# A change to a kernel

A Trainium2 kernel in Tile. Each change is traced through the code before it is run; then its result is given, and at the end why.

## The inputs

From the reference program:

~~~python
D_MODEL = 1024
BATCH = 1
SEQ = 512
DEPTH = 2
LRU_WIDTH = D_MODEL
LRU_BLOCKS = 16
LRU_BLOCK = LRU_WIDTH // LRU_BLOCKS
LRU_C = 8.0
CONV_WIDTH = 4
RET_HEADS = 4
RET_QK_DIM = D_MODEL // RET_HEADS
RET_V_DIM = D_MODEL // RET_HEADS
RET_CHUNK = 128
ROPE_BASE = 10000.0
EVEN_IN = 2 * LRU_WIDTH + RET_HEADS * (2 * RET_QK_DIM + 2 * RET_V_DIM)
EVEN_MIX = LRU_WIDTH + RET_HEADS * RET_V_DIM
SSM_INNER = 2 * D_MODEL
SSM_HEAD_DIM = 64
SSM_HEADS = SSM_INNER // SSM_HEAD_DIM
SSM_GROUPS = 4
SSM_STATE = 128
SSM_CHUNK = 128
SSM_CONV_DIM = SSM_INNER + 2 * SSM_GROUPS * SSM_STATE
SSM_IN = SSM_INNER + SSM_CONV_DIM + SSM_HEADS
PEER_HEADS = 8
PEER_KEYS = 128
PEER_EXPERTS = PEER_KEYS * PEER_KEYS
PEER_TOPK = 16
PEER_KEY_DIM = 128
PEER_TOKEN_BLOCK = 128
EPS = 1e-6
N_EVEN = (DEPTH + 1) // 2
N_ODD = DEPTH // 2
kernel_name = 'hybrid_lru_retention_ssd_peer'
~~~

The reference program's inputs, by name, type and shape:

~~~text
x: float32 [1, 512, 1024]
mix_norm: float32 [2, 1024]
ffn_norm: float32 [2, 1024]
final_norm: float32 [1024]
even_w_in: float32 [1, 1024, 6144]
lru_conv_w: float32 [1, 4, 1024]
lru_conv_b: float32 [1, 1024]
lru_w_a: float32 [1, 16, 64, 64]
lru_b_a: float32 [1, 1024]
lru_w_i: float32 [1, 16, 64, 64]
lru_b_i: float32 [1, 1024]
lru_lambda: float32 [1, 1024]
even_w_out: float32 [1, 2048, 1024]
ssm_w_in: float32 [1, 1024, 5152]
ssm_conv_w: float32 [1, 4, 3072]
ssm_conv_b: float32 [1, 3072]
ssm_dt_bias: float32 [1, 32]
ssm_a_log: float32 [1, 32]
ssm_d: float32 [1, 32]
ssm_norm: float32 [1, 2048]
ssm_w_out: float32 [1, 2048, 1024]
peer_w_q: float32 [2, 1024, 1024]
peer_sub_keys: float32 [2, 8, 2, 128, 64]
peer_u: float32 [2, 16384, 1024]
peer_v: float32 [2, 16384, 1024]
~~~

## The kernel

This version passes the check below. Parts that the changes do not touch are left out, as marked.

~~~python
# ... lines 1 to 3 stand in the diff
import concourse.bacc as bacc
import concourse.bass as bass
import concourse.tile as tile
from concourse import mybir
from concourse.bass_utils import run_bass_kernel_spmd
from concourse.masks import make_identity
F32 = mybir.dt.float32
BF = mybir.dt.bfloat16
I32 = mybir.dt.int32
U32 = mybir.dt.uint32
AF = mybir.ActivationFunctionType
OP = mybir.AluOpType
AX = mybir.AxisListType
PSUM = bass.MemoryType.PSUM
T = 512
NT = 4
D = 1024
KD = 8
EPS = 1e-6
HEADS = 8
TOPK = 16
NS = HEADS * TOPK
CAND = [16, 8, 5, 4, 3, 2, 2, 2, 1, 1, 1, 1, 1, 1, 1, 1]
NCAND = sum(CAND)
CAND8 = [8, 4, 2, 2, 1, 1, 1, 1]
NC8 = sum(CAND8)
NG = 1
# ... lines 31 to 39 stand in the diff
    nc.scalar.activation(hi, src, AF.Copy)
    return (lo_eng or nc.vector).tensor_tensor(lo, src, hi, op=OP.subtract)
def mm3(nc, out, pairs, start=True, stop=True):
    n = len(pairs)
    for i, ((ah, al), (bh, bl)) in enumerate(pairs):
        nc.tensor.matmul(out, ah, bh, start=start and i == 0, stop=False)
        nc.tensor.matmul(out, ah, bl, start=False, stop=False)
        nc.tensor.matmul(out, al, bh, start=False, stop=stop and i == n - 1)
# ... lines 48 to 54 stand in the diff
        nc = self.nc
        w = self.pool.tile([128, 1024], F32, tag="w32", name="w32", bufs=3)
        nc.sync.dma_start(w, self.drams.pop(0))
        hi = self.pool.tile([128, 1024], BF, tag="whi", name="whi", bufs=4)
# ... lines 59 to 65 stand in the diff
            self.emit()
        return tuple(p.rearrange("p (a b) -> p a b", a=a) for p in self.ready.pop(0))
def proj_t(nc, k, hT):
    w = k.W.next(KD)
    p = k.psum.tile([128, 512], F32, tag="mm", name="mm", bufs=3)
    mm3(nc, p, [((w[0][:, q], w[1][:, q]), (hT[0][:, q, :], hT[1][:, q, :])) for q in range(KD)])
    return p
def proj_rows(nc, k, hT):
    ps = [k.psum.tile([128, 512], F32, tag="acc", name="pr", bufs=4)[:, :256] for _ in range(NT)]
    for half in range(2):
        w = k.W.next(4)
        for i in range(NT):
            ts = slice(i * 128, (i + 1) * 128)
            mm3(nc, ps[i], [((hT[0][:, 4 * half + q, ts], hT[1][:, 4 * half + q, ts]), (w[0][:, q], w[1][:, q]))
                            for q in range(4)], start=half == 0, stop=half == 1)
    return ps
def norm_rows(nc, k, i, g, out):
    s = k.small.tile([128, 3], F32, tag="ss", name="ss", bufs=4)
    nc.scalar.activation(k.junk, k.x[i], AF.Square, accum_out=s[:, 0:1])
    nc.scalar.activation(s[:, 1:2], s[:, 0:1], AF.Sqrt, scale=1.0 / D, bias=k.eps)
    nc.vector.reciprocal(s[:, 2:3], s[:, 1:2])
    nc.vector.scalar_tensor_tensor(out, k.x[i], s[:, 2:3], g, op0=OP.mult, op1=OP.mult)
def norm_tile(nc, k, pool, i, g, hi, lo, keep=None, where=dict(tag="hrow", bufs=2)):
    h = keep
    if h is None:
        h = pool.tile([128, D], F32, name="hrow", **where)
    norm_rows(nc, k, i, g, h)
    for c in range(0, KD, 4):
        p = k.psum.tile([128, 4, 128], F32, tag="mm", name="tp", bufs=3)
        for q in range(4):
            nc.tensor.transpose(p[:, q, :], h[:, (c + q) * 128:(c + q + 1) * 128], k.ident)
        split(nc, p, hi[:, c:c + 4], lo[:, c:c + 4])
def gain(nc, pool, g_dram, where=dict(tag="gain", bufs=1)):
    g = pool.tile([128, D], F32, name="gain", **where)
    nc.sync.dma_start(g, g_dram.to_broadcast([128, D]))
    return g
def norm_all(nc, k, pool, one, g_dram):
    hi = one.tile([128, KD, T], BF, name="hhi")
    lo = one.tile([128, KD, T], BF, name="hlo")
    g = gain(nc, pool, g_dram)
    for i in range(NT):
        ts = slice(i * 128, (i + 1) * 128)
        norm_tile(nc, k, pool, i, g, hi[:, :, ts], lo[:, :, ts])
    return hi, lo
def softplus(nc, pool, x, n):
    def t(s):
        return pool.tile([128, n], F32, tag="sp" + s, name="sp" + s, bufs=1)
    e, s, s2, acc = t("e"), t("s"), t("s2"), pool.tile([128, n], F32, tag="spa", name="spa", bufs=2)
    nc.scalar.activation(e, x, AF.Abs)
    nc.scalar.activation(e, e, AF.Exp, scale=-1.0)
    nc.vector.tensor_scalar(s, e, 2.0, None, op0=OP.add)
    nc.vector.reciprocal(s, s)
    nc.vector.tensor_mul(s, s, e)
    nc.vector.tensor_mul(s2, s, s)
    nc.vector.tensor_scalar(acc, s2, 2.0 / 15, 2.0 / 13, op0=OP.mult, op1=OP.add)
    for c in (11, 9, 7, 5, 3, 1):
        nc.vector.tensor_mul(acc, acc, s2)
        nc.vector.tensor_scalar(acc, acc, 2.0 / c, None, op0=OP.add)
    nc.vector.tensor_mul(acc, acc, s)
    nc.vector.scalar_tensor_tensor(acc, x, 0.0, acc, op0=OP.max, op1=OP.add)
    return acc
def conv(nc, p, cols, out):
    nc.scalar.activation(out, p, AF.Identity, scale=cols[:, 3:4], bias=cols[:, 4:5])
    for s in (1, 2, 3):
        nc.vector.scalar_tensor_tensor(out[:, s:], p[:, :T - s], cols[:, 3 - s:4 - s], out[:, s:],
                                       op0=OP.mult, op1=OP.add)
def out_psum(k):
    return [[k.psum.tile([128, 512], F32, tag="acc", name="po", bufs=4) for _ in range(2)] for _ in range(2)]
def out_proj(nc, k, y, p, tiles, qs):
    for q in qs:
        w = k.W.next(2)
        for n, i in enumerate(tiles):
            ts = slice(i * 128, (i + 1) * 128)
            for c in range(2):
                mm3(nc, p[n][c], [((y[0][:, q, ts], y[1][:, q, ts]), (w[0][:, c], w[1][:, c]))],
                    start=q == 0, stop=q == 15)
def out_add(nc, k, p, tiles, scale=None):
    for n, i in enumerate(tiles):
        for c in range(2):
            xs = k.x[i][:, c * 512:(c + 1) * 512]
            if scale is None:
                nc.vector.tensor_add(xs, xs, p[n][c])
            else:
                nc.vector.scalar_tensor_tensor(xs, p[n][c], scale[i], xs, op0=OP.mult, op1=OP.add)
def layer0(tc, nc, k, A, mhi, mlo):
    with ExitStack() as es:
        work = es.enter_context(tc.tile_pool(name="work0", bufs=2, reuse_waits="tile"))
        one = es.enter_context(tc.tile_pool(name="one0", bufs=1, reuse_waits="tile"))
        cs = one.tile([128, 2, T], F32, name="cs")
        nc.sync.dma_start(cs, A["rope"])
        cols = one.tile([128, 8, 8], F32, name="cols")
        nc.sync.dma_start(cols, A["lru_cols"])
# ... lines 158 to 160 left out
        nc.vector.tensor_scalar(nl, cols[:, :, 7], -1.0, None, op0=OP.mult)
        sp = softplus(nc, one, nl, 8)
        sp2 = one.tile([128, 8], F32, name="sp2")
        nc.vector.tensor_scalar(sp2, sp, 2.0, None, op0=OP.mult)
        sp4 = one.tile([128, 8], F32, name="sp4")
        nc.vector.tensor_scalar(sp4, sp, -4.0, None, op0=OP.mult)
        hb = one.tile([128, 8, 2], F32, name="hb")
        nc.vector.tensor_scalar(hb, cols[:, :, 5:7], 0.5, None, op0=OP.mult)
        def tl(s, b=2):
            return work.tile([128, T], F32, tag=s, name=s, bufs=b)
        def lru(c, ga, xa):
            g = tl("g")
            g2 = tl("g2")
            nc.scalar.activation(g, ga, AF.Copy)
            nc.scalar.activation(g2, ga, AF.Square)
            nc.vector.scalar_tensor_tensor(g2, g2, 1.0 / 0.044715, g, op0=OP.add, op1=OP.mult)
            nc.scalar.activation(g2, g2, AF.Tanh, scale=0.044715 * math.sqrt(2 / math.pi))
            nc.vector.scalar_tensor_tensor(g, g2, 1.0, g, op0=OP.add, op1=OP.mult)
# ... lines 179 to 181 left out
            nc.sync.dma_start(gw, A["lru_gates"][c])
            pr = k.psum.tile([128, T], F32, tag="mm", name="mm", bufs=3)
            nc.tensor.matmul(pr, gw[:, 0, :], xc, start=True, stop=True)
            pi = k.psum.tile([128, T], F32, tag="mm", name="mm", bufs=3)
            nc.tensor.matmul(pi, gw[:, 1, :], xc, start=True, stop=True)
            tr, ti, th, ae = tl("tr", 1), tl("ti", 1), tl("th", 1), tl("ae", 1)
            nc.scalar.activation(tr, pr, AF.Tanh, scale=0.5, bias=hb[:, c, 0:1])
            nc.scalar.activation(ti, pi, AF.Tanh, scale=0.5, bias=hb[:, c, 1:2])
            nc.scalar.activation(th, tr, AF.Tanh, scale=sp2[:, c:c + 1], bias=sp2[:, c:c + 1])
            nc.scalar.activation(ae, tr, AF.Exp, scale=sp4[:, c:c + 1], bias=sp4[:, c:c + 1])
            nc.vector.scalar_tensor_tensor(xc, ti, 1.0, xc, op0=OP.add, op1=OP.mult)
            nc.vector.scalar_tensor_tensor(tr, ae, 1.0, th, op0=OP.add, op1=OP.mult)
# ... lines 194 to 212 left out
        def ret(h):
# ... lines 214 to 224 left out
                p = k.psum.tile([128, 512], F32, tag="mm", name="pS", bufs=3)[:, :n]
# ... lines 226 to 235 left out
                p = k.psum.tile([128, T], F32, tag="acc", name="py", bufs=4)
# ... lines 237 to 243 left out
            pm = k.psum.tile([128, T], F32, tag="mm", name="pm", bufs=3)
# ... lines 245 to 249 left out
            for e in range(2):
                pg = proj_t(nc, k, hT)
# ... lines 252 to 266 left out
def layer1(tc, nc, k, A, yhi, ylo):
    with ExitStack() as es:
        work = es.enter_context(tc.tile_pool(name="work1", bufs=2, reuse_waits="tile"))
        one = es.enter_context(tc.tile_pool(name="one1", bufs=1, reuse_waits="tile"))
# ... lines 271 to 291 left out
        def steps():
            s = Ctx()
            dx = one.tile([128, NT, 32], F32, name="dx")
            for i in range(NT):
                p = k.psum.tile([128, 512], F32, tag="mm", name="pd", bufs=3)[:, :32]
                ts = slice(i * 128, (i + 1) * 128)
# ... lines 298 to 303 left out
            pa = k.psum.tile([128, 512], F32, tag="mm", name="pa", bufs=3)[:, :NT * 32]
# ... lines 305 to 311 left out
        def core(g):
            xT = work.tile([128, 6, T], F32, tag="xT", name="xT", bufs=2)
            for c in range(6):
# ... lines 315 to 320 left out
                nc.vector.scalar_tensor_tensor(xT[:, c], t, 1.0, cv, op0=OP.add, op1=OP.mult)
            bch = work.tile([128, 2, T], BF, tag="bch", name="bch")
            bcl = work.tile([128, 2, T], BF, tag="bcl", name="bcl")
            split(nc, xT[:, 4:6], bch, bcl)
            sz = work.tile([128, NT, 512], F32, tag="sz", name="sz", bufs=2)
            for j in range(2):
                for i, p in enumerate(proj_rows(nc, k, hT)):
                    z = sz[:, i, j * 256:(j + 1) * 256]
                    nc.scalar.activation(z, p, AF.Tanh, scale=0.5)
                    nc.vector.scalar_tensor_tensor(z, z, 1.0, p, op0=OP.add, op1=OP.mult)
            for i in range(NT):
                chunk(g, i, xT, bch, bcl, sz)
        def chunk(g, i, xT, bch, bcl, sz):
            ts = slice(i * 128, (i + 1) * 128)
            hs = slice(g * 8, (g + 1) * 8)
            px = k.psum.tile([128, 4, 128], F32, tag="acc", name="px", bufs=4)
            for c in range(4):
                nc.tensor.transpose(px[:, c], xT[:, c, ts], k.ident)
            x = work.tile([128, 8, 64], F32, tag="xrow", name="xrow")
            nc.scalar.activation(x.rearrange("p a b -> p (a b)"), px.rearrange("p a b -> p (a b)"), AF.Copy)
            xd = work.tile([128, 8, 64], F32, tag="xd", name="xd", bufs=1)
            nc.vector.tensor_mul(xd, x, S.dt[:, i, hs, None].to_broadcast([128, 8, 64]))
            xh = work.tile([128, 8, 64], BF, tag="xh", name="xh")
            xl = work.tile([128, 8, 64], BF, tag="xl", name="xl")
            split(nc, xd, xh, xl)
            pc = k.psum.tile([128, 512], F32, tag="acc", name="pc", bufs=4)[:, :128]
            mm3(nc, pc, [((bch[:, 0, ts], bcl[:, 0, ts]), (bch[:, 1, ts], bcl[:, 1, ts]))])
            cb = work.tile([128, 128], F32, tag="cb", name="cb")
            nc.scalar.activation(cb, pc, AF.Copy)
            last = work.tile([128, 8], F32, tag="last", name="last")
            M = []
            for q in range(2):
                pq = k.psum.tile([128, 4, 128], F32, tag="mm", name="pq", bufs=3)
                nc.tensor.matmul(pq.rearrange("p a b -> p (a b)"), identb,
                                 far[:, None, :].to_broadcast([128, 4, 128]), start=True, stop=False)
                for j in range(4):
                    hh = g * 8 + q * 4 + j
                    nc.tensor.matmul(pq[:, j], S.a[:, i, hh:hh + 1].to_broadcast([128, 128]), tri,
                                     start=False, stop=j == 3)
                m = work.tile([128, 4, 128], F32, tag="m32", name="m32", bufs=1)
                for j in range(4):
                    hh = g * 8 + q * 4 + j
                    nc.scalar.activation(m[:, j], pq[:, j], AF.Exp, bias=S.na[:, i, hh:hh + 1])
                nc.vector.tensor_copy(last[:, q * 4:q * 4 + 4], pq[:, :, 127])
                nc.vector.tensor_mul(m, m, cb[:, None, :].to_broadcast([128, 4, 128]))
                mh = work.tile([128, 4, 128], BF, tag="mh", name="mh", bufs=3)
                ml = work.tile([128, 4, 128], BF, tag="ml", name="ml", bufs=3)
                split(nc, m, mh, ml)
                M.append((mh, ml))
            py = k.psum.tile([128, 8, 64], F32, tag="acc", name="py", bufs=4)
            for h in range(8):
                mh, ml = M[h // 4]
                mm3(nc, py[:, h], [((mh[:, h % 4], ml[:, h % 4]), (xh[:, h], xl[:, h]))])
            y = work.tile([128, 8, 64], F32, tag="y", name="y", bufs=1)
            nc.gpsimd.tensor_tensor(y, x, hp[:, 2, hs, None].to_broadcast([128, 8, 64]), op=OP.mult)
            nc.vector.tensor_add(y, y, py)
            if i:
                ph = work.tile([128, 8, 64], BF, tag="ph", name="ph", bufs=2)
                pl = work.tile([128, 8, 64], BF, tag="pl", name="pl", bufs=2)
                split(nc, prev[g], ph, pl)
                po = k.psum.tile([128, 8, 64], F32, tag="acc", name="po", bufs=4)
                mm3(nc, po.rearrange("p a b -> p (a b)"),
                    [((bch[:, 1, ts], bcl[:, 1, ts]),
                      (ph.rearrange("p a b -> p (a b)"), pl.rearrange("p a b -> p (a b)")))])
                yo = work.tile([128, 8, 64], F32, tag="xe", name="yo", bufs=2)
                nc.vector.tensor_mul(yo, po, S.ea[:, i, hs, None].to_broadcast([128, 8, 64]))
                nc.gpsimd.tensor_tensor(y, y, yo, op=OP.add)
            if i < NT - 1:
                pb = k.psum.tile([128, 512], F32, tag="acc", name="pb", bufs=4)[:, :128]
                nc.tensor.transpose(pb, xT[:, 4, ts], k.ident)
                bh = work.tile([128, 128], BF, tag="bh", name="bh")
                bl = work.tile([128, 128], BF, tag="bl", name="bl")
                split(nc, pb, bh, bl)
                ds = work.tile([128, 2, 8], F32, tag="ds", name="ds")
                nc.vector.tensor_add(ds[:, 0], last, S.na[:, i, hs])
                nc.scalar.activation(ds[:, 0], ds[:, 0], AF.Exp)
                xe = work.tile([128, 8, 64], F32, tag="xe", name="xe", bufs=2)
                nc.vector.tensor_mul(xe, xd, ds[:, 0, :, None].to_broadcast([128, 8, 64]))
                eh = work.tile([128, 8, 64], BF, tag="ph", name="eh", bufs=2)
                el = work.tile([128, 8, 64], BF, tag="pl", name="el", bufs=2)
                split(nc, xe, eh, el)
                pS = k.psum.tile([128, 8, 64], F32, tag="acc", name="pS", bufs=4)
                mm3(nc, pS.rearrange("p a b -> p (a b)"),
                    [((bh, bl), (eh.rearrange("p a b -> p (a b)"), el.rearrange("p a b -> p (a b)")))])
                if g not in prev:
                    st = prev[g] = work.tile([128, 8, 64], F32, tag="st", name="st")
                    nc.scalar.activation(st, pS, AF.Copy)
                else:
                    st = prev[g]
                    nc.scalar.activation(ds[:, 1], last, AF.Exp)
                    nc.vector.tensor_mul(st, st, ds[:, 1, :, None].to_broadcast([128, 8, 64]))
                    nc.vector.tensor_add(st, st, pS)
            yf = y.rearrange("p a b -> p (a b)")
            nc.vector.scalar_tensor_tensor(yf, yf, 0.5, sz[:, i], op0=OP.mult, op1=OP.mult)
            nc.scalar.activation(k.junk[:, :512], yf, AF.Square, accum_out=S.ss[:, i, g:g + 1])
            pt = k.psum.tile([128, 4, 128], F32, tag="acc", name="pt", bufs=4)
            for c in range(4):
                nc.tensor.transpose(pt[:, c], yf[:, c * 128:(c + 1) * 128], k.ident)
            for c in range(4):
                ch = 4 * g + c
                hi, lo = yhi[:, ch, ts], ylo[:, ch, ts]
                nc.scalar.activation(hi, pt[:, c], AF.Copy, scale=gn[:, ch:ch + 1])
                nc.vector.scalar_tensor_tensor(lo, pt[:, c], gn[:, ch:ch + 1], hi, op0=OP.mult, op1=OP.subtract)
        hT = norm_all(nc, k, work, one, A["mix_norm"][1:2])
        S = steps()
        for g in range(4):
            core(g)
        sc = []
        for i in range(NT):
            s = k.small.tile([128, 3], F32, tag="sst", name="sst", bufs=4)
            nc.vector.reduce_sum(s[:, 0:1], S.ss[:, i, :], axis=AX.X)
            nc.scalar.activation(s[:, 1:2], s[:, 0:1], AF.Sqrt, scale=1.0 / 2048, bias=k.eps)
            nc.vector.reciprocal(s[:, 2:3], s[:, 1:2])
            sc.append(s[:, 2:3])
    return sc
def layer(tc, nc, k, A, l):
    ut, vt = A["u"][l], A["v"][l]
    with ExitStack() as es:
        left = ExitStack()
        pr = es.enter_context(tc.tile_pool(name=f"ps_r{l}", bufs=1, space=PSUM, reuse_waits="tile"))
        k.psum = left.enter_context(tc.tile_pool(name=f"ps_m{l}", bufs=4, space=PSUM, reuse_waits="tile"))
        mix = left.enter_context(tc.tile_pool(name=f"mix{l}", bufs=1, reuse_waits="tile"))
        mhi = mix.tile([128, 16, T], BF, name="mhi")
        mlo = mix.tile([128, 16, T], BF, name="mlo")
        k.W.add([A["w0"][b] for b in range(48)] if l == 0 else [A["w1"][b] for b in range(40)])
        wo = [A[f"wo{l}"][b] for b in range(16)]
        k.W.share = 2
# ... lines 448 to 468 stand in the diff
        def dst(i):
            if i < ND:
                ts = slice(i * 128, (i + 1) * 128)
                HT[i] = hhi[:, :, ts], hlo[:, :, ts]
            else:
# ... lines 474 to 499 stand in the diff
            out_add(nc, k, p, (0, 1), scale)
# ... lines 501 to 542 stand in the diff
            o = 0
            for a in list(range(8)) + [8]:
                if a < 8:
                    n = CAND[a]
                    s1, s2 = top[:, :, 0, a:a + 1].to_broadcast([128, HEADS, n]), top[:, :, 1, :n]
                    i1, i2 = tf[:, :, 0, a:a + 1].to_broadcast([128, HEADS, n]), tf[:, :, 1, :n]
                else:
                    n = 8
                    s1, s2 = top[:, :, 0, 8:16], top[:, :, 1, 0:1].to_broadcast([128, HEADS, n])
                    i1, i2 = tf[:, :, 0, 8:16], tf[:, :, 1, 0:1].to_broadcast([128, HEADS, n])
# ... lines 553 to 567 stand in the diff
                if a < 4:
                    i1, i2 = tf[:, :, 0, a:a + 1].to_broadcast([128, HEADS, n]), tf[:, :, 1, :n]
                else:
# ... lines 571 to 593 stand in the diff
            eff = ef.rearrange("p h t -> p (h t)")
            gtf = gt.rearrange("p h t -> p (h t)")
            if i >= ND:
                idx[i] = one.tile([128, NS], I32, name=f"ix{i}")
                nc.vector.tensor_copy(idx[i], eff)
# ... lines 599 to 609 stand in the diff
            nc.tensor.transpose(pt[:, 0], e2[:, 1], k.ident)
            nc.tensor.transpose(pt[:, 1], e2[:, 0], k.ident)
# ... lines 612 to 725 stand in the diff
    with ExitStack() as es:
        const = es.enter_context(tc.tile_pool(name="const", bufs=1, reuse_waits="tile"))
        k.small = es.enter_context(tc.tile_pool(name="small", bufs=2, reuse_waits="tile"))
        k.W = Stream(nc, es.enter_context(tc.tile_pool(name="wst", bufs=1, reuse_waits="tile")))
        k.ident = const.tile([128, 128], F32, name="ident")
        make_identity(nc, k.ident)
        k.eps = const.tile([128, 1], F32, name="eps")
        nc.vector.memset(k.eps, EPS)
        k.junk = const.tile([128, D], BF, name="junk")
        k.x = []
        for i in range(NT):
            x = const.tile([128, D], F32, name=f"x{i}")
            nc.sync.dma_start(x, A["x"][i * 128:(i + 1) * 128, :])
            k.x.append(x)
        for l in range(2):
            layer(tc, nc, k, A, l)
        last = es.enter_context(tc.tile_pool(name="last", bufs=2, reuse_waits="tile"))
        g = last.tile([128, D], F32, tag="gain", name="gain", bufs=1)
        nc.sync.dma_start(g, A["final_norm"].to_broadcast([128, D]))
        for i in range(NT):
            h = last.tile([128, D], F32, tag="hrow", name="hrow", bufs=4)
            norm_rows(nc, k, i, g, h)
            nc.sync.dma_start(out[i * 128:(i + 1) * 128, :], h)
def cblocks(w):
    n = w.shape[1] // 128
    return w.reshape(KD, 128, n, 128).transpose(2, 1, 0, 3).reshape(n, 128, 1024)
def rblocks(w):
    k4, n = w.shape[0] // 512, w.shape[1] // 256
    return w.reshape(k4, 4, 128, n, 256).transpose(3, 0, 2, 1, 4).reshape(n * k4, 128, 1024)
def percol(a):
    return a.reshape(-1, 128).T
def arrays(i):
    i = {n: np.asarray(a) for n, a in i.items()}
# ... lines 759 to 765 left out
    wq, wk, wg = cblocks(w[:, 2048:3072]), cblocks(w[:, 3072:4096]), cblocks(w[:, 5120:])
    wv = rblocks(w[:, 4096:5120])
    order = []
    for g in range(4):
        s = slice(2 * g, 2 * g + 2)
        order += [np.stack([wx[s], wa[s]], axis=1).reshape(4, 128, 1024), wq[s], wk[s], wv[s], wg[s]]
# ... lines 772 to 776 left out
    for s, n in enumerate(("lru_w_a", "lru_w_i")):
# ... lines 778 to 784 left out
    for g in range(4):
        s, c = slice(g * 512, (g + 1) * 512), slice(g * 128, (g + 1) * 128)
        order += [cblocks(wx[:, s]), cblocks(wb[:, c]), cblocks(wc[:, c]), rblocks(wz[:, s])]
    d["w1"] = np.concatenate(order)
    d["w_dt"] = wdt.reshape(KD, 128, 32).transpose(1, 0, 2)
# ... lines 790 to 796 left out
    d["wq"] = np.stack([cblocks(i["peer_w_q"][l]) for l in range(2)])
    keys = np.zeros((2, 128, HEADS, 256), f)
# ... lines 799 to 801 left out
    for l in range(2):
        d[f"u{l}"], d[f"v{l}"] = i["peer_u"][l], i["peer_v"][l]
        d[f"ut{l}"] = i["peer_u"][l].reshape(KEYS, 128, KD, 128).transpose(0, 3, 2, 1).reshape(KEYS, 128, 1024)
# ... lines 805 to 814 left out
    d["cpos"] = np.concatenate([np.arange(NCAND)] + [starts[a] + np.arange(n) for a, n in enumerate(CAND8)]
                               ).astype(f).reshape(1, NCAND + NC8)
    d["iota"] = np.arange(128, dtype=f).reshape(1, 128)
    return {n: np.ascontiguousarray(a) for n, a in d.items()}
def kernel(**inputs):
    d = arrays(inputs)
    nc = bacc.Bacc("TRN2", target_bir_lowering=False, num_devices=1)
    A = {n: nc.dram_tensor(n + "_in", a.shape, mybir.dt.from_np(a.dtype), kind="ExternalInput").ap()
         for n, a in d.items()}
    for n in ("u", "v", "ut"):
        A[n] = [A[n + "0"], A[n + "1"]]
    out = nc.dram_tensor("out", (T, D), F32, kind="ExternalOutput").ap()
    with tile.TileContext(nc) as tc:
        program(tc, A, out)
    r = run_bass_kernel_spmd(nc, [{n + "_in": a for n, a in d.items()}], core_ids=[0])
    return r.results[0]["out"].reshape(1, T, D)
~~~

## The check

Each version is built for the chip and then run in the instruction-level simulator with its race detector on. The run must end, and the outputs must be finite and agree with the reference within bounds. A version can fail by a data race, a semaphore race, a deadlock, NaN or inf, wrong values, a read of memory that it has not written, or a refusal by the build. The simulator fills memory that was never written with NaN and refuses most reads of bytes that still belong to an earlier tile. Tile gives a tile its slot at its first write; tiles of one tag take their slots in the order in which the code first writes them, while other ready work may be reordered; a deadlock over slots is found when the kernel is built. The race detector takes semaphore waits and drains, with what follows from them, as order. Queue order serves between TensorE's matmuls and transposes, except in the row-tile case below; on another engine it does not order a compute instruction's write after an earlier compute instruction's read, whatever the distance. It also counts as data races, when nothing orders them, two engines on one PSUM bank and 32-partition quadrant, reads included; two matmuls from different row tiles of one tiling mode into one bank and quadrant; and two Pool instructions in which different Q7 cores both read or both write the same 16 partitions, the cores being counted from each operand's start partition. A wait on an engine's compute instruction covers its earlier compute instructions. Most reads of SBUF or PSUM bytes last written under another tensor's name are refused, padding included.

## Change 1, to the kernel above

~~~diff
--- before.py
+++ after.py
@@ -1,3 +1,4 @@
+import itertools
 import math
 from contextlib import ExitStack
 import numpy as np
@@ -31,9 +32,30 @@
 ND = NT - NG
 TD = ND * 128
 KEYS = 128
-PHASES = [22, 22, 21, 21, 21, 21]
+PHASES = [18, 22, 22, 22, 22, 22]
 MB = max(PHASES)
 GB = 16
+AHEAD = 12
+EARLY = 8
+LEAD = 6
+PACE = 1
+LATE = 8
+OUT1 = 6
+HEADS1 = 6
+UP1 = 4
+START = PHASES[0] - 1
+SPARE = MB - PHASES[0]
+FIRST = EARLY + AHEAD + SPARE
+def place(j):
+    if j < EARLY:
+        return 0
+    return 2 if EARLY + AHEAD <= j < FIRST else 1
+RUN = [0, FIRST]
+for b in range(1, KEYS):
+    kept = sum(place(j) == 1 for j in range(b, RUN[-1]))
+    RUN.append(min(KEYS, RUN[-1] + max(AHEAD + 1 - kept, 0)))
+assert RUN[-1] == KEYS and all(RUN[b + 1] > b for b in range(KEYS))
+SLACK = 10
 class Ctx:
     pass
 def split(nc, src, hi, lo, lo_eng=None):
@@ -48,7 +70,7 @@
 class Stream:
     def __init__(self, nc, pool, ahead=3):
         self.nc, self.pool, self.drams, self.ready, self.ahead = nc, pool, [], [], ahead
-        self.share, self.count = 0, 0
+        self.share, self.count, self.splits = 0, 0, []
     def add(self, drams):
         self.drams += drams
     def emit(self):
@@ -59,7 +81,7 @@
         lo = self.pool.tile([128, 1024], BF, tag="wlo", name="wlo", bufs=4)
         self.count += 1
         eng = nc.vector if self.share and self.count % self.share == 0 else nc.gpsimd
-        self.last = split(nc, w, hi, lo, eng)
+        self.splits.append(split(nc, w, hi, lo, eng))
         self.ready.append((hi, lo))
     def next(self, a):
         while len(self.ready) < self.ahead and self.drams:
@@ -448,21 +470,22 @@
         scale = (layer0, layer1)[l](tc, nc, k, A, mhi, mlo)
         k.lay = lay = es.enter_context(tc.tile_pool(name=f"lay{l}", bufs=2, side="right", reuse_waits="tile"))
         one = es.enter_context(tc.tile_pool(name=f"one_p{l}", bufs=1, side="right", reuse_waits="tile"))
+        late = ExitStack()
+        rt = late.enter_context(tc.tile_pool(name=f"rt{l}", bufs=2, side="right", reuse_waits="tile"))
         wq = [A["wq"][l, b] for b in range(8)]
-        k.W.add(wo + wo[:6] + wq + wo[6:] + wq)
+        k.W.add(wo + wo[:OUT1] + wq[:HEADS1] + wo[OUT1:] + wq[HEADS1:] + wq)
         hhi = one.tile([128, KD, TD], BF, name="hh")
         hlo = one.tile([128, KD, TD], BF, name="hl")
         hn = {}
         for i in range(ND, NT):
             hn[i] = one.tile([128, D], F32, name=f"hn{i}")
-        cpos = one.tile([128, NCAND + NC8, 8], BF, name="cpos")
-        cio = lay.tile([128, NCAND + NC8], F32, tag="cio", name="cio", bufs=1)
+        cpos = rt.tile([128, NCAND + NC8, 8], BF, tag="cpos", name="cpos", bufs=1)
+        cio = rt.tile([128, NCAND + NC8], F32, tag="cio", name="cio", bufs=1)
         nc.sync.dma_start(cio, A["cpos"].to_broadcast([128, NCAND + NC8]))
         nc.vector.tensor_copy(cpos, cio[:, :, None].to_broadcast([128, NCAND + NC8, 8]))
         i1T = one.tile([128, TD], BF, name="i1T")
         i2T = one.tile([128, TD], BF, name="i2T")
-        gh = one.tile([128, TD], BF, name="gh")
-        gl = one.tile([128, TD], BF, name="gl")
+        ghl = one.tile([128, 2, TD], BF, name="ghl")
         idx, gates = {}, {}
         SC = {}
         HT = {}
@@ -474,26 +497,24 @@
                 hx = lay.tile([128, 2, KD, 128], BF, tag="g", name="hx", bufs=7)
                 HT[i] = hx[:, 0], hx[:, 1]
             return HT[i]
+        def query(tiles, heads, pool, tag, bufs):
+            for i in tiles:
+                if i not in SC:
+                    SC[i] = lay.tile([128, HEADS, 128], F32, tag="g", name="qT", bufs=7)
+            hi, lo = HT[tiles[0]]
+            if len(tiles) > 1:
+                ts = slice(tiles[0] * 128, tiles[-1] * 128 + 128)
+                hi, lo = hhi[:, :, ts], hlo[:, :, ts]
+            for h in heads:
+                w = k.W.next(KD)
+                p = pool.tile([128, 512], F32, tag=tag, name="pq", bufs=bufs)
+                mm3(nc, p[:, :len(tiles) * 128], [((w[0][:, q], w[1][:, q]), (hi[:, q], lo[:, q])) for q in range(KD)])
+                for n, i in enumerate(tiles):
+                    nc.scalar.activation(SC[i][:, h], p[:, n * 128:(n + 1) * 128], AF.Copy)
         def tail():
             g = gain(nc, scratch, A["ffn_norm"][l:l + 1])
             def norm_ffn(i):
                 norm_tile(nc, k, scratch, i, g, *dst(i), hn.get(i))
-            def query(tiles):
-                for i in tiles:
-                    SC[i] = lay.tile([128, HEADS, 128], F32, tag="g", name="qT", bufs=7)
-                for h in range(HEADS):
-                    w = k.W.next(KD)
-                    p = k.psum.tile([128, 512], F32, tag="mm", name="pq", bufs=3)
-                    if tiles[-1] < ND:
-                        ts = slice(tiles[0] * 128, tiles[-1] * 128 + 128)
-                        mm3(nc, p[:, :len(tiles) * 128],
-                            [((w[0][:, q], w[1][:, q]), (hhi[:, q, ts], hlo[:, q, ts])) for q in range(KD)])
-                    for n, i in enumerate(tiles):
-                        hi, lo = HT[i]
-                        o = p[:, n * 128:(n + 1) * 128]
-                        if tiles[-1] >= ND:
-                            mm3(nc, o, [((w[0][:, q], w[1][:, q]), (hi[:, q], lo[:, q])) for q in range(KD)])
-                        nc.scalar.activation(SC[i][:, h], o, AF.Copy)
             y = (mhi, mlo)
             p = out_psum(k)
             out_proj(nc, k, y, p, (0, 1), range(16))
@@ -501,42 +522,53 @@
             norm_ffn(0)
             norm_ffn(1)
             p = out_psum(k)
-            out_proj(nc, k, y, p, (2, 3), range(6))
-            query([0, 1])
-            route(0)
-            route(1)
-            out_proj(nc, k, y, p, (2, 3), range(6, 16))
+            out_proj(nc, k, y, p, (2, 3), range(OUT1))
+            query([0, 1], range(HEADS1), k.psum, "mm", 3)
+            steps = [routing(0), routing(1)]
+            for st in steps:
+                for _ in itertools.islice(st, 2 * HEADS1):
+                    pass
+            out_proj(nc, k, y, p, (2, 3), range(OUT1, 16))
+            query([0, 1], range(HEADS1, HEADS), k.psum, "mm", 3)
             with tc.high_priority(offset=3000):
-                out_add(nc, k, p, (2, 3), scale)
+                out_add(nc, k, p[:1], (2,), scale)
                 norm_ffn(2)
-                norm_ffn(3)
-            query([2, 3])
+                out_add(nc, k, p[1:], (3,), scale)
+            query([2], range(HEADS), k.psum, "mm", 3)
+            for st in steps:
+                for _ in st:
+                    pass
+            norm_ffn(3)
         def route(i):
+            for _ in routing(i):
+                pass
+        def routing(i):
             wk = lay.tile([128, 1024], F32, tag="g", name="wk", bufs=7)
             top = wk[:, 0:256].rearrange("p (h q t) -> p h q t", h=HEADS, q=2)
             tf = wk[:, 256:512].rearrange("p (h q t) -> p h q t", h=HEADS, q=2)
             best = wk[:, 512:640].rearrange("p (h t) -> p h t", h=HEADS)
             ef = wk[:, 768:896].rearrange("p (h t) -> p h t", h=HEADS)
             gt = wk[:, 896:1024].rearrange("p (h t) -> p h t", h=HEADS)
-            pf = lay.tile([128, HEADS, TOPK], BF, tag="pf", name="pf")
-            ui = lay.tile([128, 384], U32, tag="ui", name="ui", bufs=1)
+            pf = rt.tile([128, HEADS, TOPK], BF, tag="pf", name="pf")
+            ui = rt.tile([128, 384], U32, tag="ui", name="ui", bufs=2)
             ti = ui[:, 0:256].rearrange("p (h q t) -> p h q t", h=HEADS, q=2)
             pos = ui[:, 256:384].rearrange("p (h t) -> p h t", h=HEADS)
             for h in range(HEADS):
-                key = lay.tile([128, 256], F32, tag="key", name="key")
+                key = rt.tile([128, 256], F32, tag="key", name="key")
                 nc.scalar.dma_start(key, A["keys"][l, h])
                 ps = pr.tile([128, 512], F32, tag="r", name="ps")[:, :256]
                 nc.tensor.matmul(ps, SC[i][:, h], key, start=True, stop=True)
-                sc = lay.tile([128, 2, 128], F32, tag="sc", name="sc", bufs=2)
+                sc = rt.tile([128, 2, 128], F32, tag="sc", name="sc", bufs=2)
                 nc.scalar.activation(sc.rearrange("p a b -> p (a b)"), ps, AF.Copy)
                 for p in range(2):
-                    s2 = lay.tile([128, 128], F32, tag="sc2", name="sc2")
+                    s2 = rt.tile([128, 128], F32, tag="sc2", name="sc2")
                     s = sc[:, p]
                     nc.vector.max(top[:, h, p, 0:8], s)
                     nc.vector.max_index(ti[:, h, p, 0:8], top[:, h, p, 0:8], s)
                     nc.vector.match_replace(s2, top[:, h, p, 0:8], s, -3.0e38)
                     nc.vector.max(top[:, h, p, 8:16], s2)
                     nc.vector.max_index(ti[:, h, p, 8:16], top[:, h, p, 8:16], s2)
+                    yield
             nc.vector.tensor_copy(tf, ti)
             cc = lay.tile([128, 2, HEADS, NCAND], F32, tag="g", name="cc", bufs=7)
             cand, ce = cc[:, 0], cc[:, 1]
@@ -553,15 +585,17 @@
                 nc.vector.tensor_tensor(cand[:, :, o:o + n], s1, s2, op=OP.add)
                 nc.vector.scalar_tensor_tensor(ce[:, :, o:o + n], i1, 128.0, i2, op0=OP.mult, op1=OP.add)
                 o += n
+            yield
             for h in range(HEADS):
-                c2 = lay.tile([128, NCAND], F32, tag="c2", name="c2")
+                c2 = rt.tile([128, NCAND], F32, tag="c2", name="c2")
                 nc.vector.max(best[:, h, 0:8], cand[:, h])
                 nc.vector.max_index(pos[:, h, 0:8], best[:, h, 0:8], cand[:, h])
                 nc.vector.match_replace(c2, best[:, h, 0:8], cand[:, h], -3.0e38)
                 nc.vector.max(best[:, h, 8:16], c2)
                 nc.vector.max_index(pos[:, h, 8:16], best[:, h, 8:16], c2)
+                yield
             nc.vector.tensor_copy(pf, pos)
-            c8 = lay.tile([128, HEADS, NC8], F32, tag="c8", name="c8", bufs=1)
+            c8 = rt.tile([128, HEADS, NC8], F32, tag="c8", name="c8", bufs=1)
             o = 0
             for a in range(5):
                 n = CAND8[a] if a < 4 else 4
@@ -571,23 +605,26 @@
                     i1, i2 = tf[:, :, 0, 4:8], tf[:, :, 1, 0:1].to_broadcast([128, HEADS, n])
                 nc.vector.scalar_tensor_tensor(c8[:, :, o:o + n], i1, 128.0, i2, op0=OP.mult, op1=OP.add)
                 o += n
+            yield
             for j0, h0, nh in ((0, 0, 8), (8, 0, 4), (8, 4, 4)):
                 n = NCAND if j0 else NC8
                 src = (ce if j0 else c8)[:, h0:h0 + nh, :, None].to_broadcast([128, nh, n, 8])
                 at = cpos[:, None, :n] if j0 else cpos[:, None, NCAND:]
-                eq = lay.tile([128, 4 * NCAND * 8], BF, tag="eq", name="eq", bufs=1)[:, :nh * n * 8]
+                eq = rt.tile([128, 4 * NCAND * 8], BF, tag="eq", name="eq", bufs=1)[:, :nh * n * 8]
                 eq = eq.rearrange("p (h c j) -> p h c j", h=nh, c=n)
                 nc.vector.tensor_tensor(eq, at.to_broadcast([128, nh, n, 8]),
                                         pf[:, h0:h0 + nh, None, j0:j0 + 8].to_broadcast([128, nh, n, 8]),
                                         op=OP.is_equal)
-                em = lay.tile([128, 4 * NCAND * 8], F32, tag="em", name="em", bufs=1)[:, :nh * n * 8]
+                yield
+                em = rt.tile([128, 4 * NCAND * 8], F32, tag="em", name="em", bufs=1)[:, :nh * n * 8]
                 em = em.rearrange("p (h c j) -> p h c j", h=nh, c=n)
                 nc.vector.tensor_tensor(em, eq, src, op=OP.mult)
                 nc.vector.tensor_reduce(ef[:, h0:h0 + nh, j0:j0 + 8], em.rearrange("p h c j -> p h j c"),
                                         op=OP.add, axis=AX.X)
+                yield
             nc.vector.tensor_tensor(gt, best, best[:, :, 0:1].to_broadcast([128, HEADS, TOPK]), op=OP.subtract)
             nc.scalar.activation(gt, gt, AF.Exp)
-            s = lay.tile([128, HEADS], F32, tag="es", name="es")
+            s = rt.tile([128, HEADS], F32, tag="es", name="es")
             nc.vector.tensor_reduce(s, gt, op=OP.add, axis=AX.X)
             nc.vector.reciprocal(s, s)
             nc.vector.tensor_mul(gt, gt, s[:, :, None].to_broadcast([128, HEADS, TOPK]))
@@ -599,11 +636,11 @@
                 gates[i] = one.tile([128, NS], F32, name=f"gt{i}")
                 nc.vector.tensor_copy(gates[i], gtf)
                 return
-            ei = lay.tile([128, 2, NS], I32, tag="ei", name="ei", bufs=1)
+            ei = rt.tile([128, 2, NS], I32, tag="ei", name="ei", bufs=1)
             nc.vector.tensor_copy(ei[:, 0], eff)
             nc.vector.tensor_scalar(ei[:, 1], ei[:, 0], 7, None, op0=OP.logical_shift_right)
             nc.vector.tensor_scalar(ei[:, 0], ei[:, 0], 127, None, op0=OP.bitwise_and)
-            e2 = lay.tile([128, 2, NS], F32, tag="e2", name="e2", bufs=1)
+            e2 = rt.tile([128, 2, NS], F32, tag="e2", name="e2", bufs=1)
             nc.vector.tensor_copy(e2, ei)
             ts = slice(i * 128, (i + 1) * 128)
             pt = pr.tile([128, 4, 128], F32, tag="r", name="pt")
@@ -612,114 +649,163 @@
             nc.tensor.transpose(pt[:, 2], gtf, k.ident)
             nc.scalar.activation(i1T[:, ts], pt[:, 0], AF.Copy)
             nc.scalar.activation(i2T[:, ts], pt[:, 1], AF.Copy)
-            split(nc, pt[:, 2], gh[:, ts], gl[:, ts])
-        b = 0
-        for n in PHASES:
-            k.W.add([A["ut"][l][j] for j in range(b, b + n)] + [A["v"][l][j * 128:(j + 1) * 128] for j in range(b, b + n)])
-            b += n
+            split(nc, pt[:, 2], ghl[:, 0, ts], ghl[:, 1, ts])
+        uw = [A["ut"][l][j] for j in range(KEYS)]
+        vw = [A["v"][l][j * 128:(j + 1) * 128] for j in range(KEYS)]
+        k.W.add(uw[:UP1] + wq)
+        for b in range(KEYS):
+            k.W.add(uw[max(UP1, RUN[b]):RUN[b + 1]] + [vw[b]])
         scratch = left.enter_context(tc.tile_pool(name=f"scr{l}", bufs=1, reuse_waits="tile"))
         tail()
         left.close()
         k.W.share = 0
         with ExitStack() as e2:
             work = e2.enter_context(tc.tile_pool(name=f"work_p{l}", bufs=2, reuse_waits="tile"))
-            psum = k.psum = e2.enter_context(tc.tile_pool(name=f"ps_p{l}", bufs=2, space=PSUM, reuse_waits="tile"))
+            psum = k.psum = e2.enter_context(tc.tile_pool(name=f"ps_p{l}", bufs=1, space=PSUM, reuse_waits="tile"))
             iot = work.tile([128, KEYS, GB], BF, name="iot", bufs=1)
-            io = lay.tile([128, 128], F32, tag="sc2", name="io")
+            io = work.tile([128, 128], F32, name="io", bufs=1)
             nc.sync.dma_start(io, A["iota"].to_broadcast([128, 128]))
             nc.vector.tensor_copy(iot, io[:, :, None].to_broadcast([128, KEYS, GB]))
             def gather(tab, i, s):
                 g = lay.tile([128, D], F32, tag="g", name="g", bufs=7)
-                with tc.issue_after(k.W.last.ins):
+                with tc.issue_after(k.W.splits[-PACE].ins):
                     nc.gpsimd.indirect_dma_start(out=g, out_offset=None, in_=tab,
                                                  in_offset=bass.IndirectOffsetOnAxis(ap=idx[i][:, s:s + 1], axis=0))
                 return g
             def gathered():
-                for i in range(ND, NT):
-                    h = one.tile([128, NS], F32, name=f"hk{i}")
-                    for s in range(NS):
-                        g = gather(ut, i, s)
-                        nc.vector.tensor_tensor_reduce(k.junk, g, hn[i], op0=OP.mult, op1=OP.add, scale=1.0, scalar=0.0,
-                                                       accum_out=h[:, s:s + 1])
-                        yield
-                    nc.scalar.activation(h, h, AF.Gelu_apprx_tanh)
-                    nc.vector.tensor_mul(h, h, gates[i])
-                    for s in range(NS):
-                        g = gather(vt, i, s)
-                        nc.vector.scalar_tensor_tensor(k.x[i], g, h[:, s:s + 1], k.x[i], op0=OP.mult, op1=OP.add)
-                        yield
+                todo = [(tab, i, s) for i in range(ND, NT) for tab in (0, 1) for s in range(NS)]
+                rows = []
+                h = {i: one.tile([128, NS], F32, name=f"hk{i}") for i in range(ND, NT)}
+                for n in range(len(todo) + LEAD):
+                    if n < len(todo):
+                        tab, i, s = todo[n]
+                        rows.append(gather((ut, vt)[tab], i, s))
+                    if n >= LEAD:
+                        tab, i, s = todo[n - LEAD]
+                        g = rows.pop(0)
+                        if tab == 0:
+                            with tc.issue_after(mark[0]):
+                                nc.vector.tensor_tensor_reduce(k.junk, g, hn[i], op0=OP.mult, op1=OP.add, scale=1.0,
+                                                               scalar=0.0, accum_out=h[i][:, s:s + 1])
+                            if s == NS - 1:
+                                nc.scalar.activation(h[i], h[i], AF.Gelu_apprx_tanh)
+                                nc.vector.tensor_mul(h[i], h[i], gates[i])
+                        else:
+                            with tc.issue_after(mark[0]):
+                                nc.vector.scalar_tensor_tensor(k.x[i], g, h[i][:, s:s + 1], k.x[i], op0=OP.mult,
+                                                               op1=OP.add)
+                    yield
+            mark = [None]
             steps = gathered()
-            left = [2 * KEYS - PHASES[0], NG * 2 * NS]
+            ticks = KEYS - START + KEYS - RUN[START + 1] - SLACK
+            pace = [0, 0]
             def tick():
-                n = -(-left[1] // max(left[0], 1))
-                for _ in range(n):
-                    next(steps, None)
-                left[0] -= 1
-                left[1] -= n
+                pace[0] += 1
+                want = -(-pace[0] * (NG * 2 * NS + LEAD) // ticks)
+                for _ in itertools.islice(steps, want - pace[1]):
+                    pass
+                pace[1] = want
             H = {}
             def up(b):
                 w = k.W.next(KD)
-                p = psum.tile([128, 512], F32, tag="u", name="pu", bufs=2)[:, :TD]
+                p = (psum if b >= FIRST or b % 3 == 0 else ahead).tile([128, 512], F32, tag="u", name="pu")[:, :TD]
                 mm3(nc, p, [((w[0][:, q], w[1][:, q]), (hhi[:, q], hlo[:, q])) for q in range(KD)])
-                H[b] = work.tile([128, TD], F32, tag="H", name="H", bufs=MB)
+                if place(b) == 0:
+                    H[b] = he.tile([128, TD], F32, name="He")
+                elif place(b) == 2:
+                    H[b] = G0[:, MB - FIRST + b]
+                else:
+                    H[b] = work.tile([128, TD], F32, tag="H", name="H", bufs=AHEAD + 1)
                 nc.scalar.activation(H[b], p, AF.Gelu_apprx_tanh)
             def gate_group(G, t0, b0, n):
                 ts = slice(t0, t0 + GB)
                 o2 = work.tile([128, KEYS, GB], BF, tag="o2", name="o2")
+                eng = nc.vector if b0 else nc.gpsimd
                 nc.vector.tensor_tensor(o2, iot, i2T[:, None, ts].to_broadcast([128, KEYS, GB]), op=OP.is_equal)
                 o1 = work.tile([128, 3, MB, GB], BF, tag="o1", name="o1")[:, :, :n]
                 nc.vector.tensor_tensor(o1[:, 0], iot[:, b0:b0 + n], i1T[:, None, ts].to_broadcast([128, n, GB]),
                                         op=OP.is_equal)
-                nc.vector.tensor_tensor(o1[:, 1], o1[:, 0], gh[:, None, ts].to_broadcast([128, n, GB]), op=OP.mult)
-                nc.vector.tensor_tensor(o1[:, 2], o1[:, 0], gl[:, None, ts].to_broadcast([128, n, GB]), op=OP.mult)
-                pv = [psum.tile([128, 512], F32, tag="v", name="pg", bufs=5)[:, :GB * MB]
-                      .rearrange("p (t s b) -> p t s b", t=GB // 2, s=2) for _ in range(2)]
-                for t in range(GB):
-                    nc.tensor.matmul(pv[t // 8][:, t % 8, :, :n], o2[:, :, t], o1[:, 1:3, :, t], start=True, stop=True)
-                gs = work.tile([128, MB, GB], F32, tag="gs", name="gs", bufs=1)
+                nc.vector.tensor_tensor(o1[:, 1:3], o1[:, 0:1].to_broadcast([128, 2, n, GB]),
+                                        ghl[:, :, None, ts].to_broadcast([128, 2, n, GB]), op=OP.mult)
                 for c in range(2):
-                    gv = gs[:, :n, c * 8:c * 8 + 8]
-                    nc.scalar.activation(gv, pv[c][:, :, 0, :n].rearrange("p t b -> p b t"), AF.Copy)
-                    nc.vector.tensor_add(G[:, :n, t0 + c * 8:t0 + c * 8 + 8], gv,
-                                         pv[c][:, :, 1, :n].rearrange("p t b -> p b t"))
-            b0 = 0
+                    if b0:
+                        pv = pr.tile([128, 512], F32, tag="r", name="pg")
+                    else:
+                        pv = ahead.tile([128, 512], F32, tag="g", name="pg", bufs=3)
+                    pv = pv[:, :GB * MB].rearrange("p (t s b) -> p t s b", t=GB // 2, s=2)
+                    for t in range(8):
+                        nc.tensor.matmul(pv[:, t, :, :n], o2[:, :, c * 8 + t], o1[:, 1:3, :, c * 8 + t], start=True, stop=True)
+                    gs = work.tile([128, 8, 2, MB], F32, tag="gs", name="gs")[:, :, :, :n]
+                    nc.scalar.activation(gs, pv[:, :, :, :n], AF.Copy)
+                    gv = gs.rearrange("p t s b -> p s b t")
+                    eng.tensor_tensor(G[:, :n, t0 + c * 8:t0 + c * 8 + 8], gv[:, 0], gv[:, 1], op=OP.add)
+            def gate_tile(q):
+                pool = gb if q % 2 else work
+                return pool.tile([128, MB, TD], F32, tag="G", name="G", bufs=1)
+            for i in range(2, ND):
+                route(i)
+            G = G0 = gate_tile(0)
+            pre = ExitStack()
+            ahead = pre.enter_context(tc.tile_pool(name=f"ps_a{l}", bufs=2, space=PSUM, reuse_waits="tile"))
+            he = late.enter_context(tc.tile_pool(name=f"early{l}", bufs=EARLY, side="right", reuse_waits="tile"))
+            groups = range(0, TD, GB)
+            for t0 in groups:
+                gate_group(G, t0, 0, PHASES[0])
+            for j in range(RUN[1]):
+                if j == UP1:
+                    query(range(ND, NT), range(HEADS), pr, "r", 1)
+                up(j)
+            pre.close()
+            ps_v = e2.enter_context(tc.tile_pool(name=f"ps_v{l}", bufs=1, space=PSUM, reuse_waits="tile"))
+            acc = [ps_v.tile([128, 512], F32, name=f"acc{j}") for j in range(2 * ND)]
+            def block(b, g):
+                if b:
+                    for j in range(RUN[b], RUN[b + 1]):
+                        up(j)
+                        if b > START:
+                            tick()
+                a = work.tile([128, TD], F32, tag="a32", name="a32")
+                nc.vector.tensor_mul(a, H[b], g)
+                ah = work.tile([128, TD], BF, tag="ah", name="ah")
+                al = work.tile([128, TD], BF, tag="al", name="al")
+                mark[0] = split(nc, a, ah, al).ins
+                w = k.W.next(2)
+                for i in range(ND):
+                    ts = slice(i * 128, (i + 1) * 128)
+                    for c in range(2):
+                        mm3(nc, acc[2 * i + c], [((ah[:, ts], al[:, ts]), (w[0][:, c], w[1][:, c]))],
+                            start=b == 0, stop=b == KEYS - 1)
+            others = itertools.chain(*(routing(i) for i in range(max(2, ND), NT)))
+            b, gb = 0, None
             for q, n in enumerate(PHASES):
-                G = work.tile([128, MB, TD], F32, tag="G", name="G", bufs=1)
-                groups = list(range(0, TD, GB))
-                if q == 0:
-                    for i in range(2, ND):
-                        route(i)
-                for t0 in groups:
-                    gate_group(G, t0, b0, n)
+                more, Gn, lag = iter(groups if q + 1 < len(PHASES) else ()), None, LATE if q == 0 else 0
+                done = 0
                 for j in range(n):
-                    up(b0 + j)
-                    if q > 0:
+                    if b < LATE:
+                        for _ in itertools.islice(others, 7):
+                            pass
+                    elif b == LATE:
+                        for _ in others:
+                            pass
+                        late.close()
+                        gb = e2.enter_context(tc.tile_pool(name=f"gate{l}", bufs=1, side="right", reuse_waits="tile"))
+                    if j == lag and q + 1 < len(PHASES):
+                        Gn = gate_tile(q + 1)
+                    want = min(len(groups), -(-(j + 1 - lag) * len(groups) // max(n - 2 - lag, 1)))
+                    for t0 in itertools.islice(more, max(want - done, 0)):
+                        gate_group(Gn, t0, b - j + n, PHASES[q + 1])
+                        done += 1
+                    block(b, G[:, j])
+                    if b >= START:
                         tick()
-                if q == 0:
-                    for i in range(max(2, ND), NT):
-                        route(i)
-                acc = [psum.tile([128, 512], F32, tag="v", name="acc", bufs=5) for _ in range(2 * ND - 1)]
-                acc.append(pr.tile([128, 512], F32, tag="r", name="acc"))
-                for j in range(n):
-                    a = work.tile([128, TD], F32, tag="a32", name="a32")
-                    nc.vector.tensor_mul(a, H[b0 + j], G[:, j])
-                    ah = work.tile([128, TD], BF, tag="ah", name="ah", bufs=3)
-                    al = work.tile([128, TD], BF, tag="al", name="al", bufs=3)
-                    split(nc, a, ah, al)
-                    w = k.W.next(2)
-                    for i in range(ND):
-                        ts = slice(i * 128, (i + 1) * 128)
-                        for c in range(2):
-                            mm3(nc, acc[2 * i + c], [((ah[:, ts], al[:, ts]), (w[0][:, c], w[1][:, c]))],
-                                start=j == 0, stop=j == n - 1)
-                    tick()
-                for i in range(ND):
-                    for c in range(2):
-                        xs = k.x[i][:, c * 512:(c + 1) * 512]
-                        nc.vector.tensor_add(xs, xs, acc[2 * i + c])
-                b0 += n
+                    b += 1
+                G = Gn
             for _ in steps:
                 pass
+            for i in range(ND):
+                for c in range(2):
+                    xs = k.x[i][:, c * 512:(c + 1) * 512]
+                    nc.vector.tensor_add(xs, xs, acc[2 * i + c])
 def program(tc, A, out):
     nc = tc.nc
     k = Ctx()
~~~

### Trace

1. Hunks in order.
- Constants: PHASES becomes [18,22,22,22,22,22], MB=22. New: RUN and place().
- Stream: `splits` list replaces `last`.
- layer: new right-side pool `rt`; weight order recut; gh/gl become `ghl`.
- query: takes heads, pool and tag; routing becomes a generator; tail interleaves them.
- Expert phase: PSUM pools `ps_p` (1), `ps_a` (u 2, g 3), `ps_v` (six acc); SBUF pools `early` and `gate`; H tag 13 slots plus G0 columns 18..21; gate_group per half; LEAD=6 gather pipeline; one accumulation over 128 blocks.

2. RUN by hand. FIRST=8+12+4=24, RUN[1]=24.
- b=1: kept over 1..23 is j=8..19, 12, so RUN[2]=25. b=2..8: kept 13, RUN stays 25.
- b=9: kept 12, RUN[10]=26, then one per block to RUN[21]=37 at b=20.
- b=21..24: 24..36 is 13 kept, no growth. b=25: RUN[26]=38, then RUN[b+1]=b+13 up to 128 at b=115.
Both asserts hold: every RUN[b+1]>b and the list ends at 128.

3. Does the weight stream match its readers? Added: `wo + wo[:OUT1] + wq[:HEADS1] + wo[OUT1:] + wq[HEADS1:] + wq`. Tail reads 16 wo, 6 wo, 6 heads, 10 wo, 2 heads, then 8 heads for tile 2. Next come `uw[:UP1] + wq`; the up loop does up 0..3, query of tile 3 at `if j == UP1`, then up 4..23. Block 0 skips ups and reads vw[0]; block b reads uw[RUN[b]:RUN[b+1]], then vw[b]. Identical order.

4. H slots. Early H[0..7] use eight He tiles; H[8..19] take 12 of 13 slots; H[20..23] go to `G0[:, MB - FIRST + b]`, columns 18..21. Phase 0 gates write `G[:, :n]`, columns 0..17, so they are disjoint. up(24) in block 1 takes slot 13; up(25) in block 9 takes the slot of H[8], read in block 8. Middle, b=25: live kept before up(37) is 12. At the end RUN saturates. No shortage.

5. Can G0's late readers deadlock? Gate tile 2 uses tag G of `work`, bufs=1. Its first gate_group is written in code at b=18, while H[20..23] in G0 are read at blocks 20..23. The first write to gate tile 2 must wait for block 23's `nc.vector.tensor_mul(a, H[b], g)`. What waits behind it: two gs slots fill, one pg sits in pr's "r", and two o1/o2 pairs fill. By b=23 eight groups are coded, all waiting among themselves. Does block 23 need any of these? It needs g from G1 (fully written at b=15), a32/ah/al, stream weights, and acc banks. None carries a gate tag. Gathers use lay "g", and their `issue_after` edges point at earlier instructions. Other ready work may be reordered, so blocks 18..23 proceed and release G0. There is no cycle.

6. Later gates: gate tile 1 comes from `gate`, opened at b==8 just before `if j == lag` with lag=8. `want` at j=8 is ceil(24/8)=3, at j=15 it is 24. For j<8 it is not positive and `max(want - done, 0)` yields none. Phase 1: j=19 gives 24 groups. Gate tile 3 reuses G1 from b=40, after its last read at b=39. The last phase gets an empty iterator. Base index `b - j + n` is the next phase's start: 0+18=18, 18+22=40.

7. PSUM banks. Tail: r 1 + mm 3 + acc 4 = 8. Ahead stage: r 1 + u 1 + ps_a 2+3 = 7. Main: 1+1+6 = 8. `up` uses `ahead` only for b<24, all before `pre.close()`. gate_group uses it only for b0=0, also before. Each acc is its own bank with start only at b==0, so one `first_mm` opens each group; the Trainium skill's PSUM page requires that and forbids a second open group clearing it. In pg each matmul stands alone, so cleared bits lose nothing.

8. Does gpsimd touch PSUM? For b0=0 `eng` is gpsimd, but it reads gv, a view of gs in SBUF filled by `nc.scalar.activation(gs, pv...)`, and writes G in SBUF. The PSUM page's ban is respected. Shapes: gs [128,8,2,n] viewed as s,b,t gives [128,n,8], matching G's slice. All operands start at partition 0. The pg slice is 16*22=352 columns, t=8, s=2, b=22; matmul out and rhs are both [128,2,n].

9. The merged multiply writes `o1[:, 1:3]` and reads `o1[:, 0:1]` broadcast, which do not overlap; ghl's halves were written by `split(..., ghl[:, 0, ts], ghl[:, 1, ts])` for tiles 0, 1 in tail and 2 in `route(2)`, before the first gate_group.

10. Routing. `2*HEADS1` = 12 yields is exactly heads 0..5, which query has written; heads 6, 7 follow the second query. Tile 3: qT written at j==4, `others` takes 7 steps per block, and there are 16+1+8+1+6=32 steps. It is drained by b=8, before `late.close()`. He[7] was last read in block 7. Lay "g" first writes: qT0, qT1, wk0, wk1, qT2, cc0, cc1, hx; the eighth takes qT0's slot, free after routing(0)'s last head. No loop.

11. Gathers: ticks=111+(128-34)-10=195 of 205 calls, want reaches 262 = 256+6. Seven rows live at n>=6 with 7 slots; row n+1 reuses the row consumed at n. h is finished at n=133, first used at n=134. mark[0] is set since block 0. idx[3] is written by b=8, the first gather is after block 17. x[3] gathers and final adds to x[0..2] are disjoint.

12. Space at the peak (rt and early open), bytes per partition:
- const 18976, small 256, wst 28672, lay 28672, one 20992: 97568.
- work: 4096+512+19968+8192+4224+2816+33792+3072+3072 = 79744.
- rt 22912, early 12288.
Total 212512 against about 212,800: about 300 bytes spare. The same count of the earlier version gives 212128, so the limit is at least about that. After `late.close()`, 177312+33792=211104. It fits, narrowly; the SBUF page gives the usable size only as ≈208 KiB.

13. Pool nesting: right side lay, one, rt, early; late pops early then rt; gate follows. PSUM: pr, ps_p, ps_a popped, ps_v. Stack order holds. `ahead`, `he`, `gb` are bound before their first use; `gate_tile(0)` does not evaluate gb.

14. No fault stands. The riskiest new access is H[20..23] in G0 under the one-slot G tag; it closes because block 23's multiply needs nothing behind gate tile 2. The thin space margin comes second. The forecast is a pass.

Verdict before the run: it passes the check (chance of passing: 80 in 100).

### Result

The version passed the check.

## Why change 1 passed

A near version deadlocked:

~~~text
DeadlockException: Deadlock detected!
Tile ui_3511 (needed by I-3520, InstMaxIndex from kernel.py::567) is waiting for a slot of tag 'ui' (without tag= or offset=, a tile's tag is its name) of pool 'rt0' (bufs=1); all of that tag's slots are held by ui_3400.
Tile sc2_3536 (needed by I-3539, InstMatchReplace from kernel.py::568) is waiting for a slot of tag 'sc2' (without tag= or offset=, a tile's tag is its name) of pool 'rt0' (bufs=2); all of that tag's slots are held by sc2_3518, sc2_3524.
Tile ps_3568 (needed by I-3569, InstMatmult from kernel.py::560) is waiting for a slot of tag 'r' of pool 'ps_r0' (bufs=1); all of that tag's slots are held by ps_3550.
[cut]
~~~

From that version to this one:

~~~diff
--- before.py
+++ after.py
@@ -551,5 +551,5 @@
             gt = wk[:, 896:1024].rearrange("p (h t) -> p h t", h=HEADS)
             pf = rt.tile([128, HEADS, TOPK], BF, tag="pf", name="pf")
-            ui = rt.tile([128, 384], U32, tag="ui", name="ui", bufs=1)
+            ui = rt.tile([128, 384], U32, tag="ui", name="ui", bufs=2)
             ti = ui[:, 0:256].rearrange("p (h q t) -> p h q t", h=HEADS, q=2)
             pos = ui[:, 256:384].rearrange("p (h t) -> p h t", h=HEADS)
~~~

Change 1 runs both routings in pieces: `for _ in itertools.islice(st, 2 * HEADS1)` takes heads 0 to 5 of `routing(0)`, then heads 0 to 5 of `routing(1)`, and only the later `for _ in st` resumes tile 0. Tile 0's `ui` is last read by `nc.vector.tensor_copy(pf, pos)`, after its heads 6 and 7, so both `ui` tiles are live together. `bufs=2` gives each a slot.

The near version had `bufs=1`. `ui_3511` waits for the slot that `ui_3400` holds, and its first writer is I-3520, a `max_index`. The numbers differ by 111: six heads of 18 tiles and instructions each, then `wk`, `pf` and `ui` of the next call. So these are tile 1's and tile 0's `ui`.

Each `s2` is read by `max_index(ti[...])`, so `sc2_3518` and `sc2_3524` stay held, `sc2_3536` waits, and `ps_3568` queues behind `ps_3550`. Tiles of one tag are first written in code order, so tile 0's heads 6 and 7 wait behind these for `sc2` and "r". The read that frees `ui_3400` never comes.

The rule comes from the check's statement on slots and from the message. The earlier kernel also had `bufs=1`, but `route(0)` ended before `route(1)` began.

On a chip. No chip run of this version is shown, and a pass in the simulator leaves that open.

The trace in hindsight. The forecast was right. The recounts agree: 12 steps per first pass and 32 per routing, RUN[18]=34, 195 of 205 ticks, 212512 bytes, and 212128 for the earlier version.

Step 10 came closest: it saw the split at head 6, but followed only the seven "g" slots before writing "No loop." Tag `ui` and its two overlapping tiles were never tested, and step 14 named G0 as the riskiest access. The build settles the thin space margin of step 12 and, since a deadlock over slots is found there, the G0 wait of step 5.

To carry over. When whole calls become generators advanced in turns, count for each shared tag how many tiles are live between first write and last read across all the generators, and compare that with its `bufs`.
